# A change to a kernel

A Trainium2 kernel in raw Bass. Each change is traced through the code before it is run; then its result is given, and at the end why.

## The inputs

From the reference program:

~~~python
D_MODEL = 1024
BATCH = 1
SEQ = 256
DEPTH = 4
DEC_BATCH = 1
DEC_SEQ = 64
PAST_LEN = 128
CHUNK = 64
N_MIXERS = 3
N_A = (DEPTH + 2) // 3
N_B = (DEPTH + 1) // 3
N_C = DEPTH // 3
NORM_EPS = 1e-6
ROPE_THETA = 500000.0
Q_BLOCK = 128
A_HEADS = 16
A_HEAD_DIM = 64
A_KV_HEADS = 2
A_ROT = A_HEAD_DIM // 4
IDX_HEADS = 8
IDX_DIM = 64
IDX_ROT = IDX_DIM // 4
TOPK_MAX = 256
A_O_Q = A_HEADS * A_HEAD_DIM
A_O_K = A_O_Q + A_KV_HEADS * A_HEAD_DIM
A_O_V = A_O_K + A_KV_HEADS * A_HEAD_DIM
A_O_QI = A_O_V + IDX_HEADS * IDX_DIM
A_O_KI = A_O_QI + IDX_DIM
A_IN = A_O_KI + IDX_HEADS
B_HEAD_DIM = 64
B_HEADS = D_MODEL // B_HEAD_DIM
B_DECAY_LORA = 64
B_ICL_LORA = 64
B_GATE_LORA = 128
B_GN_EPS = 64e-5
C_HEADS = 16
C_NOPE = 64
C_ROPE = 32
C_V = 64
C_Q_RANK = 512
C_KV_RANK = 256
C_IN = C_Q_RANK + C_KV_RANK + C_ROPE
D_FF = 2816
CONV_W = 3
kernel_name = 'hybrid_dsa_rwkv7_mla_convffn_step'
F32 = jnp.float32
~~~

The reference program's inputs, by name, type and shape:

~~~text
x_prompt: float32 [1, 256, 1024]
x_sample: float32 [1, 64, 1024]
cache_a_k: float32 [2, 1, 128, 2, 64]
cache_a_v: float32 [2, 1, 128, 2, 64]
cache_a_idx: float32 [2, 1, 128, 64]
state_b_wkv: float32 [1, 1, 16, 64, 64]
state_b_shift: float32 [1, 1, 1024]
cache_c_latent: float32 [1, 1, 128, 256]
cache_c_rope: float32 [1, 1, 128, 32]
state_ffn_conv: float32 [4, 1, 2, 5632]
n_mix: float32 [4, 1024]
n_ffn: float32 [4, 1024]
n_final: float32 [1024]
a_w_in: float32 [2, 1024, 1864]
a_w_out: float32 [2, 1024, 1024]
b_mu: float32 [1, 6, 1024]
b_w_rkv: float32 [1, 3, 1024, 1024]
b_w0: float32 [1, 1024]
b_w1: float32 [1, 1024, 64]
b_w2: float32 [1, 64, 1024]
b_a0: float32 [1, 1024]
b_a1: float32 [1, 1024, 64]
b_a2: float32 [1, 64, 1024]
b_g1: float32 [1, 1024, 128]
b_g2: float32 [1, 128, 1024]
b_k_k: float32 [1, 1024]
b_k_a: float32 [1, 1024]
b_r_k: float32 [1, 16, 64]
b_ln_w: float32 [1, 1024]
b_ln_b: float32 [1, 1024]
b_w_out: float32 [1, 1024, 1024]
c_w_in: float32 [1, 1024, 800]
c_g_q: float32 [1, 512]
c_g_kv: float32 [1, 256]
c_w_uq: float32 [1, 512, 1536]
c_w_ukv: float32 [1, 256, 2048]
c_w_out: float32 [1, 1024, 1024]
f_w_up: float32 [4, 1024, 5632]
f_w_conv: float32 [4, 3, 5632]
f_b_conv: float32 [4, 5632]
f_w_down: float32 [4, 2816, 1024]
~~~

## The kernel

This version passes the check below. Parts that the changes do not touch are left out, as marked.

~~~python
from contextlib import ExitStack
import numpy as np
import concourse.bass as bass
from concourse import mybir
F32 = mybir.dt.float32
F32R = mybir.dt.float32r
ALU = mybir.AluOpType
ACT = mybir.ActivationFunctionType
D, KD = 1024, 8
SEQ, DEC, PAST = 256, 64, 128
T = DEC + SEQ
KEYS = PAST + T
# ... lines 13 to 16 left out
PAIRS = 8
# ... lines 18 to 41 left out
def constants():
# ... lines 43 to 51 left out
    def tables(rot):
        half = rot // 2
        inv = np.float32(500000.0) ** (-np.arange(half, dtype=np.float32) / np.float32(half))
        ang = (pos[:, None] * inv[None, :]).astype(np.float32)
        return np.cos(ang).T, np.sin(ang).T
    def rotate(rot, base, n, m):
        p = np.zeros((n, m), np.float32)
        half = rot // 2
# ... lines 60 to 107 left out
        self.kind, self.idx, self.kt, self.w, self.loads, self.chunks = kind, idx, kt, w, loads, chunks
# ... lines 109 to 114 left out
def build(nc, i_, o_):
# ... lines 116 to 118 left out
    def cols(w, c0, n, k0=0, kt=None):
        kt = kt or w.shape[0] // 128
# ... lines 121 to 125 left out
    for layer in range(DEPTH):
        mixer, inst = layer % 3, layer // 3
# ... lines 128 to 175 left out
    with ExitStack() as ctx:
# ... lines 177 to 188 left out
        def sem(name):
# ... lines 190 to 218 left out
        def C(name, rows=128):
# ... lines 220 to 240 left out
        sums = take("sums", [128, 3, 8])
        rsum = take("rsum", [128, 3, 8])
        PT = take("PT", [128, 1024])
# ... lines 244 to 250 left out
        KIT = take("KIT", [128, KEYS])
        QIT = take("QIT", [128, 4, T])
# ... lines 253 to 261 left out
        relu = take("relu", [128, 2, 576])
# ... lines 263 to 286 left out
        LATH, LATL = (t[:, 4 * T:4 * T + 2 * KEYS].rearrange("p (k n) -> p k n", k=2) for t in (XHf, XLf))
# ... lines 288 to 290 left out
        MX = take("MX", [128, KD, T])
        R = take("R", [128, KD, T])
        K = take("K", [128, KD, T])
        VV = take("VV", [128, KD, T])
        LW = take("LW", [128, KD, T])
        A = take("A", [128, KD, T])
# ... lines 297 to 312 left out
        SLOT_B, PART_B = 4 * SLOT, 2048
        early, late = raw_at + SLOT_B * OUT0, raw_at + SLOT_B * (1 - OUT0)
        MT, Md, Mo, P0 = (chunk_parts(nm, early + PART_B * z) for z, nm in enumerate(("MT", "Md", "Mo", "P0")))
        N1, N2, N3, IQT = (chunk_parts(nm, late + PART_B * z) for z, nm in enumerate(("N1", "N2", "N3", "IQT")))
        spots = [[raw_at + SLOT_B * (2 * part + (OUT0 if odd else 1 - OUT0)) + PART_B * z for part in (1, 2) for z in range(4)]
                 for odd in range(2)]
        NT, RBT, RKT, BTt, KTt, VTt = ([chunk_parts(f"{nm}{par}", spots[par][z]) for par in range(2)]
                                       for z, nm in enumerate(("NT", "RBT", "RKT", "BTt", "KTt", "VTt")))
        DT, HT = chunk_parts("DT", spots[0][6]), chunk_parts("HT", spots[0][7])
        SSi = chunk_parts("SSi", spots[1][6])
        RH, X1, U, Z0, Z1 = (chunk_parts(nm, over + PART_B * z) for z, nm in enumerate(("RH", "X1", "U", "Z0", "Z1")))
        Z = [Z0, Z1]
        lw_at = over + 6 * size([128, KD, T])
        state_s, state_p, YC, YS, YN = (chunk_parts(nm, lw_at + PART_B * z)
# ... lines 327 to 331 left out
        psum = [ctx.enter_context(nc.psum_tensor(f"bank{b}", [128, 512], F32)) for b in range(8)]
        w_raw = [sem("w_raw0"), sem("w_raw1")]
        (w_hi, w_lo, mm_done, con_in, vec_in, x_in, cache_in, stored) = map(
            sem, "w_hi w_lo mm_done con_in vec_in x_in cache_in stored".split())
        (vt_ready, v_copied, xt_ready, x_done, sq_done, ssq_done, ms_done, rms_done, xn_done) = map(
            sem, "vt_ready v_copied xt_ready x_done sq_done ssq_done ms_done rms_done xn_done".split())
        (u_evac, c2_done, hist_done, ust_done, ffn_step, silu_done, g_done, ust_turned, ust_copied) = map(
            sem, "u_evac c2_done hist_done ust_done ffn_step silu_done g_done ust_turned ust_copied".split())
        (tile_evac, perm_done, cos_done, rope_done, turned, turned_in, rows_out, dots_done, relu_done, score_done,
         mask_done, mask_copied) = map(sem, ("tile_evac perm_done cos_done rope_done turned turned_in rows_out dots_done "
                                             "relu_done score_done mask_done mask_copied").split())
        (qk_done, max_done, exp_done, prob_done, pt_turned, pt_act, pt_dve, pv_done, oh_done, ol_done) = map(
            sem, "qk_done max_done exp_done prob_done pt_turned pt_act pt_dve pv_done oh_done ol_done".split())
        rows_turned = sem("rows_turned")
        (dve_c, act_c, pool_c, pads_set, y_turned, y_copied, xh_done, rstd_done, u_raw, cosr_done, rows_scaled) = map(
            sem, "dve_c act_c pool_c pads_set y_turned y_copied xh_done rstd_done u_raw cosr_done rows_scaled".split())
# ... lines 348 to 353 left out
        norm_of, k_ = {}, 1
        for layer in range(DEPTH):
            norm_of[layer, "mix"] = k_ - 1
            if layer % 3 == 2:
                norm_of[layer, "cq"], norm_of[layer, "ckv"] = k_, k_ + 1
                k_ += 2
            norm_of[layer, "ffn"] = k_
            k_ += 2
        norm_final = k_ - 1
        x_norms = [j for j, (_, n) in enumerate(NORMS) if n == 8]
        xs_of = {j: s for s, j in enumerate(x_norms)}
# ... lines 365 to 377 left out
            GAIN[norm_of[layer, "ffn"]] = ("n_ffn", layer)
        GAIN[norm_final] = ("n_final", 0)
        TILES = ((0, 64), (64, 128), (192, 128))
        (mix_done, rkv_evac, lora_in, lora_mid, lora_act, lora_out, lora_evac, shift_set, shift_turned, shift_out) = map(
            sem, "mix_done rkv_evac lora_in lora_mid lora_act lora_out lora_evac shift_set shift_turned shift_out".split())
        (lw_done, cc_done, decay_done, lwp_done, prev_done, kk_raw, kk_sq, hs_done, hs_root, bonus_in, bonus_out, rec_ready) = map(
            sem, "lw_done cc_done decay_done lwp_done prev_done kk_raw kk_sq hs_done hs_root bonus_in bonus_out rec_ready".split())
        (state_in, rec_pe, rec_act, rec_dve, p0_done, iqt_done, y_sq, y_var, y_root, y_normed, y_parts) = map(
            sem, "state_in rec_pe rec_act rec_dve p0_done iqt_done y_sq y_var y_root y_normed y_parts".split())
        state_stored, gate_done = sem("state_stored"), sem("gate_done")
# ... lines 388 to 413 stand in the diff
        ACT_AT = {key: z + 1 for z, key in enumerate(key for key in PE_ORDER if key[0] not in ON_DVE)}
        def bank_of(name, c):
            return psum[(PE_AT[name, c] - 1) % 8]
        def bank(name, c):
            return bank_of(name, c)[:, :].rearrange("p (q n) -> p q n", q=PAIRS)
        def taken(eng, name, c):
            if name in ON_DVE:
                eng.wait_ge(rec_dve, DVE_AT[name, c])
            else:
                eng.wait_ge(rec_act, ACT_AT[name, c])
        def over_pairs(name):
# ... lines 425 to 430 stand in the diff
        @block.sync
        def _(sp):
            sp.dma_start(con[:, :], i_["const"]).then_inc(con_in, 16)
            xs, xp = i_["x_sample"][0], i_["x_prompt"][0]
# ... lines 435 to 437 left out
            def load(n, f=None, i=None):
                s = slabs[n]
                for dst, src in s.loads:
                    sp.dma_start(raw[n % 2][:, 0:s.kt * s.w].rearrange("p (k w) -> p k w", w=s.w)[:, :, dst:dst + src.shape[2]],
# ... lines 442 to 447 left out
            while n < N:
                s = slabs[n]
                if s.kind == "up":
                    layer = s.layer
                    w = i_["f_w_up"][layer]
# ... lines 453 to 460 left out
                else:
                    wait_free(n)
                    if s.kind == "out" and s.layer == 1 and s.idx == 0:
                        sp.wait_ge(rec_pe, PE_AT["q", CHUNKS - 1])
# ... lines 465 to 471 left out
        r_, e_, q_, w_ = 0, 0, 0, 0
# ... lines 473 to 485 left out
        def _(pool):
# ... lines 487 to 515 left out
            def rope_cos(q, t_count, table, rows=128):
# ... lines 517 to 520 left out
                pool.tensor_tensor(qcos[0:rows, q % 2, :], qraw[0:rows, q % 2, :], table, ALU.mult).then_inc(cos_done, 1)
# ... lines 522 to 553 left out
            def pool_rwkv(layer):
# ... lines 555 to 568 left out
                state = i_["state_b_wkv"][0, 0].rearrange("(q e) i j -> e i q j", e=2)
                for e in range(2):
                    pool.dma_start(SSi[64 * e:64 * e + 64, :, :], state[e]).then_inc(state_in, 16)
# ... lines 572 to 579 left out
                    return pool.tensor_tensor(dst[:, :, :], src[:, :, :], over_pairs("eye"), ALU.add)
# ... lines 581 to 585 left out
                plus_eye(P0, MT).then_inc(p0_done, 1)
                for c in range(CHUNKS):
                    taken(pool, "qT", c)
                    plus_eye(IQT, N2).then_inc(iqt_done, 1)
                    if c + 1 < CHUNKS:
                        taken(pool, "mT", c + 1)
                        plus_eye(P0, MT).then_inc(p0_done, 1)
# ... lines 593 to 598 left out
            def pool_mla(layer):
# ... lines 600 to 602 left out
                pool.dma_start(cl[:, :], i_["cache_c_latent"][0, 0]).then_inc(cache_in, 16)
                pool.dma_start(cr[:, 64:96], i_["cache_c_rope"][0, 0]).then_inc(cache_in, 16)
# ... lines 605 to 623 left out
            for layer in range(DEPTH):
                mixer, inst = layer % 3, layer // 3
                if mixer == 0:
                    if inst:
                        pool.wait_ge(x_done, 8 * xs_of[norm_of[layer, "mix"]] + 8)
                    for dup in range(2):
                        for g in range(2):
                            pool.dma_start(ck[:, g, dup, :], i_["cache_a_k"][inst, 0, :, g, :]).then_inc(cache_in, 16)
                        pool.dma_start(ci[:, dup, :], i_["cache_a_idx"][inst, 0]).then_inc(cache_in, 16)
                    pool.dma_start(Vc[:, :], i_["cache_a_v"][inst, 0].rearrange("p g d -> p (g d)")).then_inc(cache_in, 16)
# ... lines 634 to 649 left out
                    pool.wait_ge(mask_done, inst + 1)
# ... lines 651 to 671 left out
        def _(pe):
# ... lines 673 to 678 left out
            def product(out, n, c0, xh, xl, m=128, start=True, stop=True, before=None):
                wh, wl = parts(n)
                kt = slabs[n].kt
                for k in range(kt):
# ... lines 683 to 687 left out
                    last = pe.matmul(out, b, xh(k), start=False, stop=(stop and k == kt - 1))
                last.then_inc(mm_done, 1)
# ... lines 690 to 705 left out
            for k in range(KD):
                if k >= 2:
                    pe.wait_ge(x_done, k - 1)
                for z, (c, n_) in enumerate(TILES):
                    last = turn(psum[k % 2][:, c:c + n_], xin[0:n_, z, k * 128:(k + 1) * 128])
                last.then_inc(xt_ready, 1)
            def qk(q, qt, kt_of, kdim):
# ... lines 713 to 718 left out
                for e in range(2):
                    last = pe.matmul(psum[5][64 * e:64 * e + 64, 0:192], qt(e)[:, 0:64], kt_of(e)[:, 0:192], start=True, stop=True)
                last.then_inc(qk_done, 1)
# ... lines 722 to 734 left out
            def values(q, vals):
# ... lines 736 to 749 left out
                for e in range(2):
                    vs = vals(e)[1]
                    last = pe.matmul(outs[e][:, 0:64], vs, PT[0:64, 896 + 64 * e:960 + 64 * e], start=False, stop=True,
                                     skip_group_check=True)
                last.then_inc(pv_done, 1)
# ... lines 755 to 765 left out
            def ffn(layer):
# ... lines 767 to 784 left out
                def down(m, j, first):
                    for half in range(2):
                        pe.wait_ge(w_lo, m * 2 + (d0 + half + 1))
                        if half == 0 and not first:
                            pe.wait_ge(x_done, m + (xb - 1))
                        if first:
                            pe.wait_ge(g_done, F0 + 11 * (half + 1))
# ... lines 792 to 795 left out
                for z in range(2):
                    last = turn(psum[6][0:88, 128 * z:128 * z + 128], ust[:, z, :, :].rearrange("p r c -> p (r c)"))
                last.then_inc(ust_turned, 1)
# ... lines 799 to 804 left out
            def dsa(layer):
                inst, s0, jn = layer // 3, first_slab[layer, "mix"], norm_of[layer, "mix"]
# ... lines 807 to 835 left out
                pe.wait_ge(rows_scaled, inst + 1)
                for z, (c, n_) in enumerate(TILES):
                    b = psum[(6, 7, 4)[z]]
                    for g in range(2):
                        turn(b[0:n_, 64 * g:64 * g + 64], KT[0:64, g, PAST + c:PAST + c + n_])
                    turn(b[0:n_, 128:256], VTf[:, c:c + n_])
                    turn(b[0:n_, 256:320], KIT[0:64, PAST + c:PAST + c + n_])
                    turn(b[0:n_, 320:448], WIf[:, c:c + n_]).then_inc(rows_turned, 1)
# ... lines 844 to 858 stand in the diff
                def pair_qk(p):
                    pe.wait_ge(rope_done, Rb + 8 + p)
                    if p == 0:
                        pe.wait_ge(relu_done, 8 * inst + 8)
# ... lines 863 to 865 left out
                for p in range(PAIRS):
# ... lines 867 to 873 left out
                    g = slice(64 * (p // 4), 64 * (p // 4) + 64)
                    values(Q + p, lambda e: (Vc[:, g], Vt[0:64, 0, g], Vt[:, 1, g], Vt[:, 2, g]))
                mixer_out(layer, lambda k: OH[:, k, :], lambda k: OL[:, k, :], lambda: pe.wait_ge(ol_done, Q + PAIRS))
            def pe_rwkv(layer):
# ... lines 878 to 889 left out
                for a in range(3):
                    r_ = (slice(0, 64), slice(64, 128), slice(0, 128))[a]
                    c_ = (slice(0, 64), slice(64, 128), slice(128, 256))[a]
                    pe.wait_ge(mix_done, 4 + a)
                    for k in range(KD):
                        last = pe.matmul(psum[4 + a][r_, 0:T], L1[:, k, c_], MX[:, k, :], start=(k == 0), stop=(k == KD - 1))
                    last.then_inc(lora_mid, 1)
                    pe.wait_ge(lora_act, a + 1)
                    for m in range(KD):
# ... lines 899 to 901 left out
                        pe.matmul(psum[i % 4][:, 0:T], L2[r_, int(a == 2), 128 * m:128 * m + 128], (LTg if a == 2 else LT)[r_, :],
# ... lines 903 to 906 left out
                        free(k)
                        pe.matmul(psum[k % 4][:, 0:T], C("headsum"), src[:, k, :], start=True, stop=True).then_inc(hs_done, 1)
                pe.wait_ge(lora_evac, 24)
                head_sums(XX, 0, lambda k: pe.wait_ge(kk_sq, 1), lambda k: k < 4 or pe.wait_ge(hs_root, k - 3))
# ... lines 911 to 1035 stand in the diff
                E, Rb, Q = E0[layer], R0[layer], Q0[layer]
                for t in range(7):
                    n = s0 + min(t // 2, 2)
                    ready(n)
                    if t >= 2:
# ... lines 1041 to 1066 left out
                for j in range(2):
# ... lines 1068 to 1070 left out
                    for st, c in enumerate((0, 128, 192, 320)):
# ... lines 1072 to 1074 left out
                        for k in range(2):
# ... lines 1076 to 1078 left out
                            last = pe.matmul(b[:, 0:512], LATL[:, k, c:c + 128], vh, start=False, stop=(k == 1))
                        last.then_inc(mm_done, 1)
# ... lines 1081 to 1127 left out
            for k in range(KD):
# ... lines 1129 to 1131 left out
                for z, (c, n_) in enumerate(TILES):
                    last = turn(psum[k % 2][0:n_, 128 * z:128 * z + 128], xn[:, k % 2, c:c + n_])
                last.then_inc(y_turned, 1)
        @block.scalar
        def _(act):
# ... lines 1137 to 1259 left out
            def dsa(layer):
                inst, s0 = layer // 3, first_slab[layer, "mix"]
# ... lines 1262 to 1264 left out
                def evac(t):
                    if t in firsts:
                        split_hi(s0 + firsts[t] + 1)
                    if t == 0:
                        root(norm_of[layer, "mix"])
                    act.wait_ge(mm_done, done + t + 1)
                    if t == 2:
                        dst = WIf[:, :]
                    elif t == 4:
                        dst = VTf[:, :]
                    else:
                        r = Rb + A_ROPE.index(t)
                        if r >= 2:
                            act.wait_ge(perm_done, r - 1)
                            act.wait_ge(cos_done, r - 1)
                        dst = qraw[:, r % 2, :]
                    act.copy(dst, psum[0 if t >= 9 or t % 2 == 0 else 2][:, 0:T]).then_inc(tile_evac, 1)
                for t in range(9):
                    evac(t)
                for z, (c, n_) in enumerate(TILES):
                    act.wait_ge(rows_turned, ROWS_BEFORE[layer] + z + 1)
                    b = psum[(6, 7, 4)[z]]
                    act.copy(Ko[0:n_, z, :], b[0:n_, 0:128])
                    act.copy(Vt[0:n_, z, :], b[0:n_, 128:256])
                    act.copy(KIo[0:n_, z, :], b[0:n_, 256:320])
                    act.copy(WI[0:n_, z, :], b[0:n_, 440:448]).then_inc(rows_out, 1)
                for h in range(8):
# ... lines 1292 to 1299 stand in the diff
                exps(Q + 1)
                for p in range(PAIRS):
                    if p + EARLY < PAIRS:
                        evac(9 + EARLY + p)
# ... lines 1304 to 1308 left out
            def act_rwkv(layer):
# ... lines 1310 to 1313 left out
                for i in range(24):
# ... lines 1315 to 1317 left out
                    act.copy((R, K, VV)[i // 8][:, i % 8, :], psum[i % 4][:, 0:T]).then_inc(rkv_evac, 1)
                for a in range(3):
                    r_ = (slice(0, 64), slice(64, 128), slice(0, 128))[a]
                    act.wait_ge(lora_mid, a + 1)
                    act.activation((LTg if a == 2 else LT)[r_, :], psum[4 + a][r_, 0:T], (ACT.Tanh, ACT.Copy, ACT.Sigmoid)[a]
                                   ).then_inc(lora_act, 1)
                    for m in range(KD):
                        act.wait_ge(lora_out, 8 * a + m + 1)
                        ps = psum[(8 * a + m) % 4][:, 0:T]
                        if a < 2:
                            act.activation((LW, A)[a][:, m, :], ps, ACT.Sigmoid, bias=vcol(("b_w0", "b_a0")[a], m)).then_inc(lora_evac, 1)
# ... lines 1329 to 1336 left out
                act.activation(XX[:, :, :], MX[:, :, :], ACT.Square).then_inc(kk_sq, 1)
# ... lines 1338 to 1340 left out
                def evac(name, c, dst):
                    act.wait_ge(rec_pe, PE_AT[name, c])
                    act.copy(dst[:, :, :], bank(name, c)).then_inc(rec_act, 1)
                def y_squares(c):
                    taken(act, "y", c)
                    act.activation(YS[:, :, :], YC[:, :, :], ACT.Square).then_inc(y_sq, 1)
                def y_roots(c):
                    act.wait_ge(y_var, c + 1)
                    act.activation(yroot[:, :], vsum[:, :], ACT.Sqrt, bias=C("eps")[:, 1:2], scale=1.0 / 64).then_inc(y_root, 1)
                evac("s0", 0, Z[0])
                evac("vt", 0, VTt[0])
# ... lines 1352 to 1391 stand in the diff
                E, Rb, Q = E0[layer], R0[layer], Q0[layer]
                done = done_after[s0 - 1]
                nq, nkv = norm_of[layer, "cq"], norm_of[layer, "ckv"]
                def evac(e_, dst, rows, cols_, b):
                    act.wait_ge(mm_done, done + e_ + 1)
                    act.copy(dst, psum[b][0:rows, 0:cols_]).then_inc(tile_evac, 1)
# ... lines 1398 to 1409 left out
                for z, (c, n_) in enumerate(TILES):
# ... lines 1411 to 1451 left out
        def _(dve):
# ... lines 1453 to 1480 left out
            def rope(q, dst, rows=128):
# ... lines 1482 to 1484 left out
                dve.tensor_tensor(dst, qcos[0:rows, q % 2, :], qsin[0:rows, :], ALU.add).then_inc(rope_done, 1)
# ... lines 1486 to 1574 left out
            def dsa(layer):
                inst, s0 = layer // 3, first_slab[layer, "mix"]
# ... lines 1577 to 1591 left out
                dve.wait_ge(turned, inst + 1)
                dve.tensor_copy(KT[:, :, 0:PAST], psum[3][:, 0:256].rearrange("p (g n) -> p g n", g=2))
                dve.tensor_copy(KIT[:, 0:PAST], psum[3][:, 256:384]).then_inc(turned_in, 1)
                parts = ((0, 128, 0, 128), (1, 128, 128, 384), (2, 64, 384, 576))
                wi_of = (1, 2, 0)
                for h in range(8):
                    dve.wait_ge(relu_done, 8 * inst + h + 1)
                    if h:
                        dve.wait_ge(score_done, 8 * inst + h)
# ... lines 1601 to 1608 left out
                dve.wait_ge(score_done, 8 * inst + 8)
# ... lines 1610 to 1626 left out
                dve.wait_ge(mask_done, inst + 1)
                dve.wait_ge(mask_copied, 16 * (inst + 1))
# ... lines 1629 to 1644 left out
            def dve_rwkv(layer):
# ... lines 1646 to 1662 left out
                for m, mu in enumerate((0, 2, 3)):
# ... lines 1664 to 1667 left out
                    dve.tensor_tensor(XL[:, :, :], MX[:, :, :], XH[:, :, :].bitcast(F32), ALU.subtract).then_inc(mix_done, 1)
# ... lines 1669 to 1697 left out
                chain(dve.tensor_tensor(MX[:, :, :], MX[:, :, :], XX[:, :, :], ALU.mult))
                for k in range(KD):
                    dve.scalar_tensor_tensor(out=XX[:, k, :], in0=R[:, k, :], scalar=vcol("b_r_k", k), in1=K[:, k, :],
                                             op0=ALU.mult, op1=ALU.mult).then_inc(bonus_in, 1)
                chain(dve.tensor_tensor(A[:, :, :], MX[:, :, :], A[:, :, :], ALU.mult))
                for k in range(KD):
                    dve.wait_ge(hs_done, 8 + k + 1)
                    dve.tensor_tensor(XX[:, k, :], psum[k % 4][:, 0:T], VV[:, k, :], ALU.mult).then_inc(bonus_out, 1)
                dve.wait_ge(decay_done, 1)
                dve.tensor_copy(Dend[:, :, :], T1[:, :, 63:T:64])
                dve.tensor_tensor(A[:, :, :], A[:, :, :], T2[:, :, :], ALU.mult)
                dve.tensor_tensor(K[:, :, :], K[:, :, :], T2[:, :, :], ALU.mult)
                dve.tensor_tensor(R[:, :, :], R[:, :, :], T1[:, :, :], ALU.mult)
                dve.wait_ge(prev_done, 1)
                f_ = [t[:, :, :].rearrange("p k n -> p (k n)") for t in (MX, LW)]
                dve.scalar_tensor_tensor(out=f_[0], in0=f_[0], scalar=-1.0, in1=f_[1], op0=ALU.mult, op1=ALU.mult).then_inc(rec_ready, 1)
                dve.wait_ge(rec_ready, 1)
                def done(ins):
                    ins.then_inc(rec_dve, 1)
                def ready(name, c):
                    dve.wait_ge(rec_pe, PE_AT[name, c])
                    return bank(name, c)
                def masked(name, c, dst, mask):
# ... lines 1721 to 1731 stand in the diff
                    if c == 1:
                        done(dve.tensor_tensor(new[:, :, :], b_, end, ALU.mult))
                    else:
                        chain(dve.tensor_tensor(new[:, :, :], b_, Z[c % 2][:, :, :], ALU.add))
                        done(dve.tensor_tensor(new[:, :, :], new[:, :, :], end, ALU.mult))
                def centre(c):
                    b_ = ready("y", c)
                    chain(dve.tensor_reduce(ysum[:, :], b_, mybir.AxisListType.X, ALU.add))
                    done(dve.scalar_tensor_tensor(out=YC[:, :, :], in0=over_rows(ysum[:, :]), scalar=-1.0 / 64, in1=b_,
                                                  op0=ALU.mult, op1=ALU.add))
                def variance(c):
                    dve.wait_ge(y_sq, c + 1)
                    dve.tensor_reduce(vsum[:, :], YS[:, :, :], mybir.AxisListType.X, ALU.add).then_inc(y_var, 1)
                def normalise(c):
                    dve.wait_ge(y_root, c + 1)
                    chain(dve.reciprocal(yinv[:, :], yroot[:, :]))
                    dve.tensor_tensor(YN[:, :, :], YC[:, :, :], over_rows(yinv[:, :]), ALU.mult).then_inc(y_normed, 1)
                def gated_rows(c):
                    cols_ = slice(64 * c, 64 * c + 64)
                    ins = dve.tensor_tensor(YS[:, :, :], ready("yt", c), G[:, :, cols_], ALU.mult)
                    done(ins)
                    dve.wait_ge(rec_dve, DVE_AT["yt", c])
                    chain(dve.tensor_tensor(YS[:, :, :], YS[:, :, :], XX[:, :, cols_], ALU.add))
                    chain(dve.tensor_copy(YH[:, :, cols_], YS[:, :, :]))
                    dve.tensor_tensor(YL[:, :, cols_], YS[:, :, :], YH[:, :, cols_].bitcast(F32), ALU.subtract).then_inc(y_parts, 1)
# ... lines 1757 to 1790 stand in the diff
                mixer_out(layer)
            def dve_mla(layer):
                s0 = first_slab[layer, "mix"]
                E, Rb, Q = E0[layer], R0[layer], Q0[layer]
# ... lines 1795 to 1865 left out
def kernel(**inputs):
# ... lines 1867 to 1876 left out
    for name, shape in _OUTS:
        outs[name] = nc.dram_tensor(f"out_{name}", shape, F32, kind="ExternalOutput").ap()
# ... lines 1879 to 1881 left out
~~~

## The check

Each version is built for the chip and then run in the instruction-level simulator with its race detector on. The run must end, and the outputs must be finite and agree with the reference within bounds. A version can fail by a data race, a semaphore race, a deadlock, NaN or inf, wrong values, a read of memory that it has not written, or a refusal by the build. The simulator fills memory that was never written with NaN and refuses most reads of bytes that still belong to an earlier tile. The race detector takes semaphore waits and drains, with what follows from them, as order. Queue order serves between TensorE's matmuls and transposes, except in the row-tile case below; on another engine it does not order a compute instruction's write after an earlier compute instruction's read, whatever the distance. It also counts as data races, when nothing orders them, two engines on one PSUM bank and 32-partition quadrant, reads included; two matmuls from different row tiles of one tiling mode into one bank and quadrant; and two Pool instructions in which different Q7 cores both read or both write the same 16 partitions, the cores being counted from each operand's start partition. A wait on an engine's compute instruction covers its earlier compute instructions. Most reads of SBUF or PSUM bytes last written under another tensor's name are refused, padding included.

## Change 1, to the kernel above

~~~diff
--- before.py
+++ after.py
@@ -388,26 +388,28 @@
         (placed, cqn_done, lat_parts, mla_turned, mla_cached, kc_rope, latf_done) = map(
             sem, "placed cqn_done lat_parts mla_turned mla_cached kc_rope latf_done".split())
         CHUNKS = 5
-        PE_ORDER = [("s0", 0)] + [(nm, 0) for nm in ("vt", "mT", "m", "bt", "kt", "nT")]
+        PE_ORDER = [(nm, 0) for nm in ("s0", "vt", "mT", "m", "bt", "kt", "nT")]
         for c in range(CHUNKS + 1):
-            inv = c < CHUNKS
-            PE_ORDER += [(nm, c) for nm in ("m2", "m2T") if inv]
-            PE_ORDER += [("rhs", c - 1)] if c else []
-            PE_ORDER += [(nm, c) for nm in ("rb", "p2", "m4", "m4T") if inv]
-            PE_ORDER += [("x1", c - 1)] if c else []
-            PE_ORDER += [(nm, c) for nm in ("rk", "p4", "m8") if inv]
-            PE_ORDER += [("u", c - 1)] if c else []
+            inv, more, d, e = c < CHUNKS, c + 1 < CHUNKS, c - 1, c + 1
+            PE_ORDER += [("m2", c), ("m2T", c)] if inv else []
+            PE_ORDER += [("rhs", d)] if c else []
+            PE_ORDER += [("m4", c), ("rb", c), ("m4T", c), ("rk", c), ("p2", c)] if inv else []
+            PE_ORDER += [("x1", d)] if c else []
+            PE_ORDER += [("nT", e)] if more else []
+            PE_ORDER += [("m8", c), ("p4", c)] if inv else []
+            PE_ORDER += [("u", d)] if c else []
             PE_ORDER += [("p8", c)] if inv else []
-            if c:
-                PE_ORDER += [("z", c - 1), ("y", c - 1)]
-            PE_ORDER += [(nm, c) for nm in ("qT", "q") if inv]
-            PE_ORDER += [(nm, c + 1) for nm in ("mT", "m") if c + 1 < CHUNKS]
+            PE_ORDER += [("y", d), ("z", d)] if c else []
+            PE_ORDER += [("qT", c)] if inv else []
+            PE_ORDER += [("mT", e)] if more else []
+            PE_ORDER += [("q", c)] if inv else []
+            PE_ORDER += [("m", e)] if more else []
+            PE_ORDER += [("zt", d)] if d in (0, CHUNKS - 1) else []
+            PE_ORDER += [("vt", e)] if more else []
             PE_ORDER += [("q2", c)] if inv else []
-            PE_ORDER += [(nm, c + 1) for nm in ("vt", "bt") if c + 1 < CHUNKS]
-            PE_ORDER += [("zt", c - 1)] if c - 1 in (0, CHUNKS - 1) else []
-            PE_ORDER += [("yt", c - 1)] if c else []
+            PE_ORDER += [("bt", e), ("kt", e)] if more else []
             PE_ORDER += [("h", c)] if inv else []
-            PE_ORDER += [(nm, c + 1) for nm in ("kt", "nT") if c + 1 < CHUNKS]
+            PE_ORDER += [("yt", d)] if c else []
         ON_DVE = ("mT", "m", "nT", "rb", "rk", "p2", "p4", "p8", "h", "z", "y", "yt")
         PE_AT = {key: z + 1 for z, key in enumerate(PE_ORDER)}
         DVE_AT = {key: z + 1 for z, key in enumerate(key for key in PE_ORDER if key[0] in ON_DVE)}
@@ -425,6 +427,7 @@
             return C(name).rearrange("p (o n) -> p o n", o=1).to_broadcast([128, PAIRS, CHUNK])
         def over_rows(t):
             return t.rearrange("p (q o) -> p q o", o=1).to_broadcast([128, PAIRS, CHUNK])
+        DOT_BANKS = ((0, 1), (2, 7), (3, 5), (4, 6))
         vec_loads = [0]
         STORES_AT = {}
         block = ctx.enter_context(nc.Block())
@@ -844,15 +847,19 @@
                 pe.wait_ge(rope_done, Rb + 7)
                 pe.wait_ge(turned_in, inst + 1)
                 pe.wait_ge(rows_out, ROWS_BEFORE[layer] + 3)
-                for h in range(8):
-                    if h >= 2:
-                        pe.wait_ge(relu_done, 8 * inst + h - 1)
-                    r_ = slice(64 * (h % 2), 64 * (h % 2) + 64)
-                    q_, k_ = QIT[r_, h // 2, :], KIT[r_, :]
-                    main, samp = psum[3 + h % 2], psum[5 + h % 2]
-                    pe.matmul(main[:, 0:128], q_[:, 64:192], k_[:, 192:320], start=True, stop=True)
-                    pe.matmul(main[:, 128:384], q_[:, 192:320], k_[:, 192:448], start=True, stop=True)
-                    pe.matmul(samp[0:64, 0:192], q_[:, 0:64], k_[:, 0:192], start=True, stop=True).then_inc(dots_done, 1)
+                for h2 in range(4):
+                    if h2 >= 2:
+                        pe.wait_ge(relu_done, 8 * inst + 2 * h2 - 2)
+                    rows = [slice(64 * e, 64 * e + 64) for e in range(2)]
+                    banks = [DOT_BANKS[(2 * h2 + e) % 4] for e in range(2)]
+                    for e in range(2):
+                        pe.matmul(psum[banks[e][0]][:, 0:128], QIT[rows[e], h2, 64:192], KIT[rows[e], 192:320], start=True, stop=True)
+                    for e in range(2):
+                        pe.matmul(psum[banks[e][0]][:, 128:384], QIT[rows[e], h2, 192:320], KIT[rows[e], 192:448], start=True, stop=True)
+                    for e in range(2):
+                        pe.matmul(psum[banks[e][1]][0:64, 0:192], QIT[rows[e], h2, 0:64], KIT[rows[e], 0:192], start=True, stop=True
+                                  ).then_inc(dots_done, 1)
+                pe.wait_ge(relu_done, 8 * inst + 6)
                 for p in range(EARLY):
                     project(9 + p)
                     perm(7 + p)
@@ -911,125 +918,135 @@
                 pe.wait_ge(hs_root, 8)
                 head_sums(XX, 8, lambda k: pe.wait_ge(bonus_in, k + 1), lambda k: k < 4 or pe.wait_ge(bonus_out, k - 3))
                 pe.wait_ge(bonus_out, 8)
-                def heads(name, c, *terms):
+                def part(name, c, lhs, rhs, crossed, opens=True, closes=True):
                     z = PE_AT[name, c] - 1
-                    if z >= 8:
+                    if opens and z >= 8:
                         taken(pe, *PE_ORDER[z - 8])
-                    out = bank_of(name, c)
+                    return bank_of(name, c), lhs, rhs, crossed, opens, closes
+                def together(*parts_):
                     for q in range(PAIRS):
-                        for w, (lhs, rhs) in enumerate(terms):
-                            for e in range(2):
-                                r_ = slice(64 * e, 64 * e + 64)
-                                last = pe.matmul(out[r_, 64 * q:64 * q + 64], lhs(r_, q), rhs(r_, q), start=(w == 0),
-                                                 stop=(w == len(terms) - 1), skip_group_check=True)
-                    last.then_inc(rec_pe, 1)
+                        for out, lhs, rhs, crossed, opens, closes in parts_:
+                            for half in range(2):
+                                i_, o = slice(64 * half, 64 * half + 64), 64 * (half ^ crossed)
+                                last = pe.matmul(out[o:o + 64, 64 * q:64 * q + 64], lhs(i_, q), rhs(i_, q),
+                                                 start=opens and (closes or q == 0), stop=closes, skip_group_check=True)
+                            if closes and q == PAIRS - 1:
+                                last.then_inc(rec_pe, 1)
                 def of(t, c=None):
                     if c is None:
                         return lambda r_, q: t[r_, q, :]
                     return lambda r_, q: t[r_, q, 64 * c:64 * c + 64]
                 def eye(r_, q):
                     return ident[r_, r_]
-                def turn_v(c):
-                    heads("vt", c, (of(VV, c), eye))
-                def key_products(c):
-                    heads("mT", c, (of(A, c), of(MX, c)))
-                    heads("m", c, (of(MX, c), of(A, c)))
-                def turn_b(c):
-                    heads("bt", c, (of(A, c), eye))
-                def turn_k(c):
-                    heads("kt", c, (of(K, c), eye))
-                    heads("nT", c, (of(K, c), of(MX, c)))
-                def right_side(c):
-                    taken(pe, "nT", c)
-                    taken(pe, "vt", c)
-                    if c == 0:
-                        taken(pe, "s0", 0)
-                    if c > 1:
-                        taken(pe, "z", c - 1)
-                    state = ((of(MX, c), of(Z[c % 2])),) if c != 1 else ()
-                    heads("rhs", c, *state, (of(NT[c % 2]), of(VTt[c % 2])))
-                def step_x1(c):
-                    taken(pe, "rhs", c)
-                    heads("x1", c, (of(DT), of(RH)))
-                def step_u(c):
-                    taken(pe, "x1", c)
-                    taken(pe, "h", c)
-                    heads("u", c, (of(HT), of(X1)))
-                def state_and_rows(c):
-                    taken(pe, "u", c)
-                    taken(pe, "kt", c)
-                    taken(pe, "rk", c)
-                    par = c % 2
-                    heads("z", c, (of(BTt[par]), of(U)), (of(KTt[par]), of(VTt[par])))
-                    state = ((of(R, c), of(Z[par])),) if c != 1 else ()
-                    heads("y", c, *state, (of(RBT[par]), of(U)), (of(RKT[par]), of(VTt[par])))
-                def state_turn(c):
-                    taken(pe, "z", c)
-                    heads("zt", c, (of(Z[(c + 1) % 2]), eye))
-                def rows_turn(c):
-                    pe.wait_ge(y_normed, c + 1)
-                    heads("yt", c, (of(YN), eye))
                 pe.wait_ge(state_in, 32)
-                heads("s0", 0, (of(SSi), eye))
-                turn_v(0)
+                together(part("s0", 0, of(SSi), eye, 0))
+                together(part("vt", 0, of(VV, 0), eye, 1))
                 pe.wait_ge(rec_ready, 1)
-                key_products(0)
-                turn_b(0)
-                turn_k(0)
-                for c in range(CHUNKS):
-                    more = c + 1 < CHUNKS
-                    taken(pe, "m", c)
-                    heads("m2", c, (of(MT), of(Md)))
-                    heads("m2T", c, (of(Md), of(MT)))
-                    if c:
-                        right_side(c - 1)
-                    heads("rb", c, (of(A, c), of(R, c)))
-                    pe.wait_ge(p0_done, c + 1)
-                    taken(pe, "m2T", c)
-                    heads("p2", c, (of(N1), of(P0)))
-                    heads("m4", c, (of(N2), of(N1)))
-                    heads("m4T", c, (of(N1), of(N2)))
-                    if c:
-                        step_x1(c - 1)
-                    heads("rk", c, (of(K, c), of(R, c)))
-                    taken(pe, "p2", c)
-                    taken(pe, "m4T", c)
-                    heads("p4", c, (of(Md), of(N3)))
-                    heads("m8", c, (of(MT), of(Md)))
-                    if c:
-                        step_u(c - 1)
-                    taken(pe, "p4", c)
-                    taken(pe, "m8", c)
-                    heads("p8", c, (of(N1), of(P0)))
-                    if c:
-                        state_and_rows(c - 1)
-                    taken(pe, "p8", c)
-                    heads("qT", c, (of(Mo), of(DT)))
-                    heads("q", c, (of(DT), of(Mo)))
+                together(part("mT", 0, of(A, 0), of(MX, 0), 1))
+                together(part("m", 0, of(MX, 0), of(A, 0), 1))
+                together(part("bt", 0, of(A, 0), eye, 1))
+                together(part("kt", 0, of(K, 0), eye, 1))
+                together(part("nT", 0, of(K, 0), of(MX, 0), 1))
+                for c in range(CHUNKS + 1):
+                    inv, more, chained, d, e, par = c < CHUNKS, c + 1 < CHUNKS, c > 0, c - 1, c + 1, (c - 1) % 2
+                    stated = chained and d != 1
+                    def rhs_state():
+                        taken(pe, "z" if d else "s0", max(d - 1, 0))
+                        return part("rhs", d, of(MX, d), of(Z[par]), 1, closes=False)
+                    def rhs_values():
+                        taken(pe, "nT", d)
+                        taken(pe, "vt", d)
+                        return part("rhs", d, of(NT[par]), of(VTt[par]), 0, opens=not stated)
+                    def y_state():
+                        return part("y", d, of(R, d), of(Z[par]), 1, closes=False)
+                    if inv:
+                        taken(pe, "m", c)
+                        m2 = part("m2", c, of(MT), of(Md), 0)
+                        if stated:
+                            together(m2, rhs_state())
+                        else:
+                            together(m2)
+                        together(part("m2T", c, of(Md), of(MT), 0))
+                    elif stated:
+                        together(rhs_state())
+                    if chained:
+                        together(rhs_values())
+                    if inv:
+                        taken(pe, "m2T", c)
+                        together(part("m4", c, of(N2), of(N1), 0), part("rb", c, of(A, c), of(R, c), 1))
+                        pe.wait_ge(p0_done, c + 1)
+                        together(part("m4T", c, of(N1), of(N2), 0), part("rk", c, of(K, c), of(R, c), 1))
+                        together(part("p2", c, of(N1), of(P0), 0))
+                    if chained:
+                        taken(pe, "rhs", d)
+                        x1 = part("x1", d, of(DT), of(RH), 0)
+                        if more:
+                            together(x1, part("nT", e, of(K, e), of(MX, e), 1))
+                        else:
+                            together(x1)
+                    elif more:
+                        together(part("nT", e, of(K, e), of(MX, e), 1))
+                    if inv:
+                        taken(pe, "m4T", c)
+                        together(part("m8", c, of(MT), of(Md), 0))
+                        taken(pe, "p2", c)
+                        together(part("p4", c, of(Md), of(N3), 0))
+                    if chained:
+                        taken(pe, "x1", d)
+                        taken(pe, "h", d)
+                        together(part("u", d, of(HT), of(X1), 0))
+                    if inv:
+                        taken(pe, "p4", c)
+                        taken(pe, "m8", c)
+                        p8 = part("p8", c, of(N1), of(P0), 0)
+                        if stated:
+                            together(p8, y_state())
+                        else:
+                            together(p8)
+                    elif stated:
+                        together(y_state())
+                    if chained:
+                        taken(pe, "u", d)
+                        taken(pe, "kt", d)
+                        taken(pe, "rk", d)
+                        together(part("y", d, of(RBT[par]), of(U), 0, opens=not stated, closes=False),
+                                 part("z", d, of(BTt[par]), of(U), 1, closes=False))
+                        together(part("y", d, of(RKT[par]), of(VTt[par]), 0, opens=False),
+                                 part("z", d, of(KTt[par]), of(VTt[par]), 1, opens=False))
+                    if inv:
+                        taken(pe, "p8", c)
+                        qT = part("qT", c, of(Mo), of(DT), 0)
+                        if more:
+                            together(qT, part("mT", e, of(A, e), of(MX, e), 1))
+                            together(part("q", c, of(DT), of(Mo), 0), part("m", e, of(MX, e), of(A, e), 1))
+                        else:
+                            together(qT)
+                            together(part("q", c, of(DT), of(Mo), 0))
+                    if d in (0, CHUNKS - 1):
+                        taken(pe, "z", d)
+                        together(part("zt", d, of(Z[1 - par]), eye, 0))
                     if more:
-                        key_products(c + 1)
-                    taken(pe, "q", c)
-                    heads("q2", c, (of(N2), of(N3)))
-                    if more:
-                        turn_v(c + 1)
-                        turn_b(c + 1)
-                    if c == 1:
-                        state_turn(0)
-                    if c:
-                        rows_turn(c - 1)
-                    taken(pe, "q2", c)
-                    pe.wait_ge(iqt_done, c + 1)
-                    heads("h", c, (of(N1), of(IQT)))
-                    if more:
-                        turn_k(c + 1)
-                c = CHUNKS - 1
-                right_side(c)
-                step_x1(c)
-                step_u(c)
-                state_and_rows(c)
-                state_turn(c)
-                rows_turn(c)
-                taken(pe, "zt", c)
+                        together(part("vt", e, of(VV, e), eye, 1))
+                    if inv:
+                        taken(pe, "q", c)
+                        q2 = part("q2", c, of(N2), of(N3), 0)
+                        if more:
+                            together(q2, part("bt", e, of(A, e), eye, 1))
+                            together(part("kt", e, of(K, e), eye, 1))
+                        else:
+                            together(q2)
+                        taken(pe, "q2", c)
+                        pe.wait_ge(iqt_done, c + 1)
+                        h = part("h", c, of(N1), of(IQT), 0)
+                        if chained:
+                            pe.wait_ge(y_normed, d + 1)
+                            together(h, part("yt", d, of(YN), eye, 1))
+                        else:
+                            together(h)
+                    else:
+                        pe.wait_ge(y_normed, d + 1)
+                        together(part("yt", d, of(YN), eye, 1))
+                taken(pe, "zt", CHUNKS - 1)
                 mixer_out(layer, lambda k: YH[:, k, :], lambda k: YL[:, k, :], lambda: pe.wait_ge(y_parts, CHUNKS))
             def pe_mla(layer):
                 s0, jn = first_slab[layer, "mix"], norm_of[layer, "mix"]
@@ -1292,8 +1309,9 @@
                     act.wait_ge(dots_done, 8 * inst + h + 1)
                     if h >= 2:
                         act.wait_ge(score_done, 8 * inst + h - 1)
-                    act.activation(relu[:, h % 2, 0:384], psum[3 + h % 2][:, 0:384], ACT.Relu)
-                    act.activation(relu[0:64, h % 2, 384:576], psum[5 + h % 2][0:64, 0:192], ACT.Relu).then_inc(relu_done, 1)
+                    main, samp = DOT_BANKS[h % 4]
+                    act.activation(relu[:, h % 2, 0:384], psum[main][:, 0:384], ACT.Relu)
+                    act.activation(relu[0:64, h % 2, 384:576], psum[samp][0:64, 0:192], ACT.Relu).then_inc(relu_done, 1)
                 for p in range(EARLY):
                     evac(9 + p)
                 exps(Q)
@@ -1352,40 +1370,40 @@
                 evac("bt", 0, BTt[0])
                 evac("kt", 0, KTt[0])
                 for c in range(CHUNKS):
-                    par = (c + 1) % 2
+                    d, e, par = c - 1, c + 1, (c + 1) % 2
                     evac("m2", c, N1)
                     evac("m2T", c, N2)
                     if c:
-                        evac("rhs", c - 1, RH)
+                        evac("rhs", d, RH)
                     evac("m4", c, Md)
                     evac("m4T", c, MT)
                     if c:
-                        evac("x1", c - 1, X1)
+                        evac("x1", d, X1)
                     evac("m8", c, N1)
                     if c:
-                        evac("u", c - 1, U)
+                        evac("u", d, U)
                     evac("qT", c, N2)
                     if c:
-                        y_squares(c - 1)
+                        y_squares(d)
                     evac("q", c, N3)
+                    if c == 1:
+                        evac("zt", 0, state_s)
                     if c:
-                        y_roots(c - 1)
+                        y_roots(d)
+                    if c + 1 < CHUNKS:
+                        evac("vt", e, VTt[par])
                     evac("q2", c, N1)
                     if c + 1 < CHUNKS:
-                        evac("vt", c + 1, VTt[par])
-                        evac("bt", c + 1, BTt[par])
-                    if c == 1:
-                        evac("zt", 0, state_s)
-                    if c + 1 < CHUNKS:
-                        evac("kt", c + 1, KTt[par])
+                        evac("bt", e, BTt[par])
+                        evac("kt", e, KTt[par])
                 c = CHUNKS - 1
                 evac("rhs", c, RH)
                 split_hi(first_slab[layer, "out"])
                 evac("x1", c, X1)
                 evac("u", c, U)
                 y_squares(c)
+                evac("zt", c, state_p)
                 y_roots(c)
-                evac("zt", c, state_p)
                 mixer_out(layer)
             def act_mla(layer):
                 s0 = first_slab[layer, "mix"]
@@ -1721,11 +1739,13 @@
                     done(dve.tensor_tensor(dst[:, :, :], ready(name, c), over_pairs(mask), ALU.mult))
                 def added(name, c, dst, old):
                     done(dve.tensor_tensor(dst[:, :, :], ready(name, c), old[:, :, :], ALU.add))
-                def keys(c):
-                    masked("mT", c, MT, "mt_diag")
+                def off_and_on(c):
                     b_ = ready("m", c)
                     dve.tensor_tensor(Md[:, :, :], b_, over_pairs("m_diag"), ALU.mult)
                     done(dve.tensor_tensor(Mo[:, :, :], b_, over_pairs("m_off"), ALU.mult))
+                def keys(c):
+                    masked("mT", c, MT, "mt_diag")
+                    off_and_on(c)
                 def state_step(c):
                     b_, new = ready("z", c), Z[(c + 1) % 2]
                     end = over_rows(Dend[:, :, c])
@@ -1757,34 +1777,37 @@
                 keys(0)
                 masked("nT", 0, NT[0], "mt_strict")
                 for c in range(CHUNKS):
-                    more, par = c + 1 < CHUNKS, c % 2
+                    more, par, d = c + 1 < CHUNKS, c % 2, c - 1
                     masked("rb", c, RBT[par], "mt_incl")
+                    masked("rk", c, RKT[par], "mt_incl")
                     dve.wait_ge(p0_done, c + 1)
                     added("p2", c, N3, P0)
-                    masked("rk", c, RKT[par], "mt_incl")
+                    if more:
+                        masked("nT", c + 1, NT[1 - par], "mt_strict")
                     added("p4", c, P0, N3)
                     added("p8", c, DT, P0)
                     if c:
-                        state_step(c - 1)
-                        centre(c - 1)
-                        variance(c - 1)
+                        centre(d)
+                        state_step(d)
                     if more:
-                        keys(c + 1)
+                        masked("mT", c + 1, MT, "mt_diag")
                     if c:
-                        normalise(c - 1)
+                        variance(d)
+                    if more:
+                        off_and_on(c + 1)
+                    if c:
+                        normalise(d)
+                    dve.wait_ge(iqt_done, c + 1)
+                    added("h", c, HT, IQT)
                     if c == 1:
                         dve.wait_ge(gate_done, 1)
                     if c:
-                        gated_rows(c - 1)
-                    dve.wait_ge(iqt_done, c + 1)
-                    added("h", c, HT, IQT)
-                    if more:
-                        masked("nT", c + 1, NT[1 - par], "mt_strict")
+                        gated_rows(d)
                 c = CHUNKS - 1
                 dve.wait_ge(rec_pe, PE_AT["y", c - 1])
                 split_lo(first_slab[layer, "out"])
+                centre(c)
                 state_step(c)
-                centre(c)
                 variance(c)
                 normalise(c)
                 gated_rows(c)
~~~

### Trace

**1. The hunks in order.**
- `PE_ORDER`: new sequence of recurrence products. It sets `PE_AT`, `DVE_AT`, `ACT_AT` and the bank `(PE_AT-1) % 8`.
- `DOT_BANKS`: four bank pairs for the index dots.
- PE `dsa`: dots issued two heads at a time, with a wait on `relu_done` of 6 afterwards.
- PE recurrence: `heads` becomes `part`/`together`, with `crossed`, `opens` and `closes`. Operands are MX, A, K, R, Z, NT, VTt, RBT and the rest.
- ACT `dsa`: relu reads the banks of `DOT_BANKS`.
- ACT recurrence: evacuations of `zt`, `vt`, `bt`, `kt` move.
- DVE: `keys` is split into `mT` and `off_and_on`.
- DVE loop: `rk`, `nT`, `y`, `z`, `h`, `yt` move.

**2. Do the counters agree with the order?** For a middle c, `PE_ORDER` gives m2, m2T, rhs, m4, rb, m4T, rk, p2, x1, nT, m8, p4, u, p8, y, z, qT, mT, q, m, vt, q2, bt, kt, h, yt, with zt before vt at c=1.
- PE increments `rec_pe` at each closing part's last matmul. The calls close m2, m2T, rhs, m4+rb, m4T+rk, p2, x1+nT, m8, p4, u, p8, y+z, qT+mT, q+m, zt, vt, q2+bt, kt, h+yt, which is the same sequence.
- DVE runs rb, rk, p2, nT, p4, p8, y (`centre`), z (`state_step`), mT, m, h, yt: the ON_DVE subsequence.
- ACT runs m2, m2T, rhs, m4, m4T, x1, m8, u, qT, q, zt, vt, q2, bt, kt, and at the end rhs, x1, u, zt.

All three agree, including the c=0 prologue (ACT: s0, vt, bt, kt). No counter is off by one.

**3. Index dots.** Head h = 2·h2+e reads rows 64e and writes `DOT_BANKS[h % 4]`: (0,1), (2,7), (3,5), (4,6). Do two row tiles meet in one bank? Head h+4 has the same e, so each bank keeps its row tile, and the e=0 and e=1 banks differ.
- At h2=2, `relu_done` ≥ 8·inst+2 covers heads 0 and 1, the last users of those banks; at h2=3 the value 4 covers heads 2 and 3.
- Each `dots_done` sits on the sample matmul, after that head's main ones.
- The added wait of 6 frees banks 0, 1, 2 and 7 (heads 0, 1, 4, 5) before `project(9 + p)`. Heads 6 and 7 stay in 3 to 6 until the wait of 8 in `pair_qk`.
- Bank 3's cached keys are out by `turned_in`; banks 6, 7 and 4 are out by `rows_out`.
- The projections' bank 0 and bank 2 evacuations precede `rows_out` on ACT. The bodies of `project` and `perm` are left out.

The printed lines show no fault here.

**4. Which half holds which head?** A, MX, K, R, VV hold head e at partitions 64e. The crossed mT, m, nT, rb, rk, vt, bt, kt land at 64(1−e). The inversion is uncrossed and stays swapped. rhs takes MX and Z crossed, and NT and VTt uncrossed; both give swapped halves. z is crossed back to natural halves, matching `Dend`; y is swapped and yt crosses it back, matching G and XX. The masks are the same for each half. The algebra is consistent.

**5. Accumulation flags.** `start=opens and (closes or q == 0)`: an opening part that does not close sets start for q=0 only, once per half. The Trainium skill's PSUM page says such a start clears the bits of the whole bank over the quadrants written. Later q then overwrite where bits are clear, and the second part adds. For d=1, `stated` is false: rhs opens and closes in `rhs_values`, and y opens with RBT. The values would be right given ordered matmuls.

**6. Do two row tiles meet in one bank and quadrant?** The row tile follows `i_ = slice(64 * half, ...)`, and the output follows `o = 64 * (half ^ crossed)`. Take c=1, d=0, the first chained trip.
- `together(m2, rhs_state())`: rhs has `crossed=1`. Half 1, rows 64–127, writes partitions 0–63 of the rhs bank; half 0 writes 64–127.
- `m2T` follows.
- `together(rhs_values())`: `crossed=0`. Half 0, rows 0–63, writes partitions 0–63 of the same bank; half 1 writes 64–127.

Thus quadrants 0–1 get first row tile 64, then row tile 0, both with K=64 and 64 output partitions: one tiling mode. The replaced `heads` had both terms of a head at the same `r_`, hence one row tile per quadrant.

**7. Does a wait come between?** After the last `rhs_state` matmul the PE meets these waits:
- the bank wait of `m2T`, on the product eight places earlier, which is before m2;
- `taken(pe, "nT", 0)` and `taken(pe, "vt", 0)`, both evacuations of prologue products, already issued long before.

`rhs_values` has `opens=not stated` = False, so it makes no bank wait. A wait could order the pair only if its increment followed from `rhs_state`. The first `rec_pe` increment after `rhs_state`'s last matmul is on m2T, and ACT's answer to that is awaited by `taken(pe, "m2T", c)`, which stands after `rhs_values`. No drain is printed between. The pair is therefore unordered except by queue order, which the check does not accept across row tiles. The PSUM page likewise leaves software to synchronise different row tiles on one bank.

**8. The same question at y.** `y_state` is crossed and issued with p8; the RBT part is uncrossed. Between them are `taken` u, kt, rk. u was issued before p8, so its evacuation does not cover `y_state`; kt and rk are older still. The same conflict occurs at d=0, 2, 3, 4. z does not share it: both its parts are crossed, so its row tiles match.

**9. Remaining hazards.** Paired parts such as y+z or m4+rb use different banks. Bank reuse by opening parts waits on the evacuation eight places back, which covers the matmuls before it. P0's rewrite by the Pool waits `mT`, after DVE's p8 add. VTt[e%2] is rewritten after z(d), its last reader. N2 is rewritten by m2T(c+1) after PE waited `iqt_done`. No cycle shows: for y at c=1, the product eight back is rk, long evacuated.

**10. Weighing.** Orders, counts, halves and flags hold. The rhs accumulation mixes two row tiles in one bank and quadrant, on every schedule, at c=1 of the RWKV layer; y repeats it. The forecast is a data race at the first `rhs_values` against `rhs_state`.

Verdict before the run: it fails with a data race (chance of passing: 5 in 100).

### Result

The version failed with a data race.

~~~text
PsumBankConflict: PSUM bank conflict (core 0): PE WRITE(bank5) and the earlier PE WRITE(bank5) both use PSUM bank 5, partitions 0-31, and nothing orders them: the earlier instruction is PE instruction #3561 and engine PE is only synchronized with PE instructions through #3495. PSUM collision: two Tensor Engine matmuls from different row tiles (stationary operands at SBUF partitions 64 and 0, tiling mode 64x64) write the same PSUM bank quadrant (partitions 0-63 and 0-63) without ordering. The PE array runs different row tiles of one tiling mode concurrently; on trn2 this is NRT error 1004 (PSUM_COLLISION) at 4 or more fp32 columns per matmul and silently wrong sums at 1-2 columns.
Prior Instruction I-4485 :  PE Matmult out=[dt.float32@bank5_set+448:[[512, 64], [1, 64]]] in=[dt.float32@Z0_161_set+33216:[[512, 64], [1, 64]], dt.float32@MX_118_set+166080:[[2560, 64], [1, 64]]] start_tensor_calc=False stop_tensor_calc=False tile_size=(64, 64) tile_position=(64, 0) 
Current Instruction I-4505 :  PE Matmult wait:S[rec_act]>=2 out=[dt.float32@bank5_set:[[512, 64], [1, 64]]] in=[dt.float32@VTt0_153_set:[[512, 64], [1, 64]], dt.float32@NT0_143_set:[[512, 64], [1, 64]]] start_tensor_calc=False stop_tensor_calc=True tile_size=(64, 64) tile_position=(0, 0) 
~~~

## Trying a fix

Steps 6 to 8 found it. Prior I-4485 is `rhs_state` on `Z0` and `MX`, tile (64, 0); current I-4505 is `rhs_values` on `VTt0` and `NT0`, tile (0, 0), both in bank5. A repair needs completion waits at rhs and y, also at c=5, where no `rec_pe` increment separates the terms.

~~~diff
--- before.py
+++ after.py
@@ -386,4 +386,5 @@
             sem, "state_in rec_pe rec_act rec_dve p0_done iqt_done y_sq y_var y_root y_normed y_parts".split())
         state_stored, gate_done = sem("state_stored"), sem("gate_done")
+        term_done = sem("term_done")
         (placed, cqn_done, lat_parts, mla_turned, mla_cached, kc_rope, latf_done) = map(
             sem, "placed cqn_done lat_parts mla_turned mla_cached kc_rope latf_done".split())
@@ -933,4 +934,5 @@
                             if closes and q == PAIRS - 1:
                                 last.then_inc(rec_pe, 1)
+                    return last
                 def of(t, c=None):
                     if c is None:
@@ -951,8 +953,11 @@
                     inv, more, chained, d, e, par = c < CHUNKS, c + 1 < CHUNKS, c > 0, c - 1, c + 1, (c - 1) % 2
                     stated = chained and d != 1
+                    terms = 2 * (d - int(d > 1))
                     def rhs_state():
                         taken(pe, "z" if d else "s0", max(d - 1, 0))
                         return part("rhs", d, of(MX, d), of(Z[par]), 1, closes=False)
                     def rhs_values():
+                        if stated:
+                            pe.wait_ge(term_done, terms + 1)
                         taken(pe, "nT", d)
                         taken(pe, "vt", d)
@@ -964,10 +969,10 @@
                         m2 = part("m2", c, of(MT), of(Md), 0)
                         if stated:
-                            together(m2, rhs_state())
+                            together(m2, rhs_state()).then_inc(term_done, 1)
                         else:
                             together(m2)
                         together(part("m2T", c, of(Md), of(MT), 0))
                     elif stated:
-                        together(rhs_state())
+                        together(rhs_state()).then_inc(term_done, 1)
                     if chained:
                         together(rhs_values())
@@ -1001,13 +1006,15 @@
                         p8 = part("p8", c, of(N1), of(P0), 0)
                         if stated:
-                            together(p8, y_state())
+                            together(p8, y_state()).then_inc(term_done, 1)
                         else:
                             together(p8)
                     elif stated:
-                        together(y_state())
+                        together(y_state()).then_inc(term_done, 1)
                     if chained:
                         taken(pe, "u", d)
                         taken(pe, "kt", d)
                         taken(pe, "rk", d)
+                        if stated:
+                            pe.wait_ge(term_done, terms + 2)
                         together(part("y", d, of(RBT[par]), of(U), 0, opens=not stated, closes=False),
                                  part("z", d, of(BTt[par]), of(U), 1, closes=False))
~~~

The last matmul of each state term increments `term_done`, and the PE waits for it before the other row tile writes that bank. For d = 0, 2, 3, 4 the counts are 1 and 2, 3 and 4, 5 and 6, 7 and 8. These matmuls carry no `rec_pe` increment, so the recurrence counts stay, and each wait follows its own increment, so no deadlock arises. The remaining risk is a later fault in this reordered recurrence or in left-out lines. Chance of passing: 86 in 100.

The patched version passed the check.

The run confirms that waits on `term_done` order both pairs of terms, with counts 1 to 8 each awaited once; it was not run on a chip. This cures the fault and keeps the banks, halves and product order. The PE waits for the state term to complete before it issues the other term. For rhs, `m2T` stands between the terms at c=1, 3 and 4 and nothing at c=5; for y no product stands between them on any trip. The rhs and y waits were not tested apart. Completion waits are needed only while the two terms keep different row tiles: two terms in one row tile, as in `heads`, need none. At y no `rec_pe` increment separates the terms on any trip, not only at c=5.

## Why change 1 failed

The deciding rule is in the PSUM page of the Trainium skill and in the message: different row tiles of one tiling mode on one bank and quadrant need synchronisation, and software has to supply it. Queue order does not supply it. Before the change, `heads` sent operands and output through the same `r_`, so each quadrant met one row tile.

A chip could be harmed too where two such matmuls are in flight at once: the page gives error 1004 at four or more columns, and these have 64. Sixteen `m2T` matmuls stand between the reported pair, so whether that pair would overlap is not shown.

The trace in hindsight. The forecast was right, by the real cause. Step 6 found the two row tiles; step 7 decided it by showing that no wait between them follows from `rhs_state`.

Step 8 is loose in two places. Its list of waits leaves out the bank wait that the opening z part makes, on p2 at c=1, which was issued before `y_state` and so orders nothing. Also, "issued with p8" fails at d=4, where c=5 has no p8 and `together(y_state())` runs alone. The missing order holds there as well, since u was issued before `y_state`. The y fault was present in the failing version by the code, though no message reports it; the patched version guards it with the even counts of `term_done`.

The counts recomputed hold: y at position 42 looks back to rk at 34. The patched version keeps the order, halves and flags of steps 2, 4 and 5, and its pass supports them. Step 3 rested partly on the left-out `project` and `perm`.

To carry over. When a change alters which partitions the matmuls into one PSUM bank read or write, list row tile and output quadrant for each of them, whether or not they accumulate. If two of one tiling mode differ in row tile on one quadrant, look between them for a drain, or for a wait that can pass only after the first one's last matmul has completed.
